# A change to a kernel

A Trainium2 kernel in Tile. Each change is traced through the code before it is run; then its result is given, and at the end why.

## The inputs

From the reference program:

~~~python
D_MODEL = 1024
BATCH = 1
SEQ = 512
DEPTH = 2
DEC_BATCH = 1
DEC_SEQ = 64
PAST_LEN = 256
CHUNK = 64
N_META = 16
D_RNN = D_MODEL
N_RNN_BLOCKS = 8
RNN_BLOCK = D_RNN // N_RNN_BLOCKS
CONV_W = 4
LRU_C = 8.0
N_HEADS = 8
HEAD_DIM = D_MODEL // (2 * N_HEADS)
V_DIM = 2 * HEAD_DIM
QK_W = N_HEADS * 2 * HEAD_DIM
D_ATT = N_HEADS * V_DIM
IN_COLS = 2 * D_RNN + 2 * QK_W + 2 * D_ATT + 2 * D_MODEL
Q_BLOCK = 128
ROPE_THETA = 10000.0
EPS = 1e-6
kernel_name = "hawk_diffattn_gated_stream_step"
F32 = jnp.float32
_drawn_inputs = setup_inputs
def setup_inputs(seed: int = 0) -> dict:
    key = jax.random.key(seed)
    ks = jax.random.split(key, 32)
    def nrm(k, shape, scale):
        return jax.random.normal(k, shape, F32) * scale
    u = jax.random.uniform(ks[12], (DEPTH, D_RNN), F32, 0.9, 0.999)
    return {
        "x_prompt": nrm(ks[0], (BATCH, SEQ, D_MODEL), 1.0),
        "x_sample": nrm(ks[1], (DEC_BATCH, DEC_SEQ, D_MODEL), 1.0),
        "cache_k": nrm(ks[2], (DEPTH, DEC_BATCH, PAST_LEN, N_HEADS, 2, HEAD_DIM), 1.0),
        "cache_v": nrm(ks[3], (DEPTH, DEC_BATCH, PAST_LEN, N_HEADS, V_DIM), 1.0),
        "state_conv": nrm(ks[4], (DEPTH, DEC_BATCH, CONV_W - 1, D_RNN), 1.0),
        "state_rnn": nrm(ks[5], (DEPTH, DEC_BATCH, D_RNN), 0.5),
        "meta_tokens": nrm(ks[6], (N_META, D_MODEL), 1.0),
        "norm_w": 1.0 + nrm(ks[7], (DEPTH, D_MODEL), 0.01),
        "w_in": nrm(ks[8], (DEPTH, D_MODEL, IN_COLS), D_MODEL ** -0.5),
        "conv_w": nrm(ks[9], (DEPTH, CONV_W, D_RNN), CONV_W ** -0.5),
        "conv_b": nrm(ks[10], (DEPTH, D_RNN), 0.01),
        "w_rg": nrm(ks[11], (DEPTH, N_RNN_BLOCKS, RNN_BLOCK, RNN_BLOCK), RNN_BLOCK ** -0.5),
        "b_rg": nrm(ks[13], (DEPTH, D_RNN), 0.01),
        "w_ig": nrm(ks[14], (DEPTH, N_RNN_BLOCKS, RNN_BLOCK, RNN_BLOCK), RNN_BLOCK ** -0.5),
        "b_ig": nrm(ks[15], (DEPTH, D_RNN), 0.01),
        "lru_lambda": jnp.log(u) - jnp.log1p(-u),
        "lambda_q1": nrm(ks[16], (DEPTH, HEAD_DIM), 0.1),
        "lambda_k1": nrm(ks[17], (DEPTH, HEAD_DIM), 0.1),
        "lambda_q2": nrm(ks[18], (DEPTH, HEAD_DIM), 0.1),
        "lambda_k2": nrm(ks[19], (DEPTH, HEAD_DIM), 0.1),
        "subln_w": 1.0 + nrm(ks[20], (DEPTH, V_DIM), 0.01),
        "w_proj_rnn": nrm(ks[21], (DEPTH, D_RNN, D_MODEL), D_RNN ** -0.5),
        "w_proj_att": nrm(ks[22], (DEPTH, D_ATT, D_MODEL), D_ATT ** -0.5),
        "w_out": nrm(ks[23], (DEPTH, D_MODEL, D_MODEL), D_MODEL ** -0.5),
        "final_norm_w": 1.0 + nrm(ks[24], (D_MODEL,), 0.01),
    }
def setup_inputs(seed=0):
    import zlib
    import numpy as np
    out = dict(_drawn_inputs(seed))
    spreads = {}
    factors = {'norm_w': 4.846,
     'b_rg': 8.0,
     'b_ig': 8.0,
     'lambda_q2': 2.682,
     'lambda_k2': 8.0,
     'subln_w': 8.0,
     'final_norm_w': 32.409,
     'cache_k': 8.0,
     'cache_v': 8.0,
     'conv_b': 4.622}
    for name, (base, spread) in spreads.items():
        noise = np.random.default_rng([zlib.crc32(name.encode()), seed]).standard_normal(out[name].shape)
        drawn = base * np.exp(spread * noise) if base else spread * noise
        out[name] = __import__('jax').numpy.asarray(drawn.astype(out[name].dtype))
    for name, factor in factors.items():
        out[name] = (out[name] * factor).astype(out[name].dtype)
    return out
~~~

## The kernel

This version passes the check below.

~~~python
import math
from contextlib import ExitStack
import numpy as np
import concourse.bass as bass
import concourse.tile as tile
from concourse import mybir
from concourse._compat import with_exitstack
import concourse._compat as _compat
def _warn_once_fixed(msg, *args, **kwargs):
    kwargs.pop("level", None)
    pass
_compat.warn_once_per_call_stack = _warn_once_fixed
_compat.log.warn_once_per_call_stack = _warn_once_fixed
try:
    import concourse.bass as _b
    _b.log.warn_once_per_call_stack = _warn_once_fixed
except Exception:
    pass
FT = mybir.dt.float32
FR = mybir.dt.float32r
BF = mybir.dt.bfloat16
I32 = mybir.dt.int32
AF = mybir.ActivationFunctionType
OP = mybir.AluOpType
AX = mybir.AxisListType
D = 1024
DEPTH = 2
NS, NM, NF = 64, 16, 512
T = NS + NM + NF
PAST = 256
NH = 8
KT = 8
EPS = 1e-6
XR, ZR, QO, KO, VO, ZA, GR, GA = [i * 1024 for i in range(8)]
TW = 596
ARENA = 46
POOL_LO = {("Z", 0), ("Z", 1), ("A", 0)}
MASKED = -3.0e38
def f32(ap):
    return ap.bitcast(FT)
def type_segments(l, c0, n):
    bounds = ((0, 64, "S"), (64, 80, "M"), (80, T, "F")) if l == 0 else ((0, 16, "M"), (16, 80, "S"), (80, T, "F"))
    out = []
    for a, b, t in bounds:
        lo, hi = max(a, c0), min(b, c0 + n)
        if lo < hi:
            out.append((lo, hi - lo, t, lo - a))
    return out
CANON = {"S": 0, "M": 64, "F": 80}
def canon_segments(l, c0, n):
    if l == 0:
        return [(c0, n, c0)]
    return [(a, m, CANON[t] + i) for a, m, t, i in type_segments(l, c0, n)]
def order_rnn():
    return ("ga0 ga1 ga2 ga3 ga4 ga5 ga6 ga7 xr0 zr0 xr1 zr1 xr2 zr2 xr3 zr3 xr4 zr4 pa0 pa1 xr5 zr5 pa2 "
            "xr6 zr6 pa3 xr7 zr7 pa4 pa5 pa6 pa7").split()
def block_order(l):
    out = [f"{x}{h}" for h in range(NH) for x in "ABVZ"] + order_rnn()
    for nm in ("gr", "pr") + (("out",) if l < DEPTH - 1 else ("outa", "outb")):
        out += [f"{nm}{j}" for j in range(KT)]
    return out
BLOCKS = [(l, nm) for l in range(DEPTH) for nm in block_order(0)]
@with_exitstack
def tile_kernel(ctx, tc, I, O):
    nc = tc.nc
    V, S, P, PE, SY = nc.vector, nc.scalar, nc.gpsimd, nc.tensor, nc.sync
    ctx.enter_context(tc.manual_schedule())
    def pool(name, **kw):
        return tc.tile_pool(name=name, bufs=1, reuse_waits="tile", **kw)
    cn = ctx.enter_context(pool("cn"))
    wp = ctx.enter_context(pool("wp"))
    sm = ctx.enter_context(pool("sm"))
    ar = ctx.enter_context(pool("ar"))
    dr = ctx.enter_context(tc.tile_pool(name="dr", bufs=1, space=bass.MemoryType.DRAM))
    ps = ctx.enter_context(pool("ps", space=bass.MemoryType.PSUM))
    def blk(name, dt=FT, w=T):
        return ar.tile([128, w], dt, name=name, tag="blk", bufs=ARENA)
    def ps_d():
        return ps.tile([128, 512], FT, name="pd", bufs=2)
    def ps_t():
        return ps.tile([128, 512], FT, name="pt", bufs=3)
    def ps_s():
        return ps.tile([128, 2, 512], FT, name="pss")
    def ps_o():
        return ps.tile([128, 512], FT, name="po")
    def small(name, n, dt=FT, bufs=2):
        return sm.tile([128, n], dt, name=name, bufs=bufs)
    seq, index = [], {}
    def add(key, *loads):
        index[key] = len(seq)
        seq.append(loads)
    for l in range(DEPTH):
        for nm in block_order(l):
            add((l, nm), I["w"][BLOCKS.index((l, nm.replace("outa", "out").replace("outb", "out")))])
    names = {n: k for k, n in index.items()}
    stg, wt = {}, {}
    def wdma(n):
        if n < len(seq):
            stg[n] = []
            for src in seq[n]:
                t = wp.tile([128, KT, 128], FT, name="stg", bufs=4)
                SY.dma_start(t, src)
                stg[n].append(t)
    def wparts(piece):
        n, q = divmod(piece, 2)
        k = slice(4 * q, 4 * q + 4)
        yield stg[n][0][:, k], wt[n][0][:, k], wt[n][1][:, k]
    def whi(piece):
        n, q = divmod(piece, 2)
        if n < len(seq):
            if q == 0:
                wt[n] = [wp.tile([128, KT, 128], FR, name=x, bufs=3) for x in ("wh", "wl")]
            for src, hi, lo in wparts(piece):
                S.activation(hi, src, AF.Copy)
    def wlo(piece, E=V):
        if piece < 2 * len(seq):
            for src, hi, lo in wparts(piece):
                E.tensor_tensor(lo, src, f32(hi), op=OP.subtract)
    deferred = []
    def later(f):
        deferred.append(f)
    def flush():
        fs = deferred[:]
        deferred.clear()
        for f in fs:
            f()
    def after_units(n, f):
        later(f if n == 1 else lambda: after_units(n - 1, f))
    active = []
    def step():
        for g in list(active):
            try:
                next(g)
            except StopIteration:
                active.remove(g)
    upto = {}
    def ahead(f, last, *x):
        for i in range(upto[f], last + 1):
            f(i, *x)
        upto[f] = max(upto[f], last + 1)
    def dense(key, xs, evac, cols, hook=None, banks=(ps_d, ps_d), within=None):
        n = index[key]
        single = len(cols) == 1
        ahead(wdma, n + 3 + single)
        wh, wl = wt[n]
        xh, xl = xs
        for hf, (c0, m) in enumerate(cols):
            p = banks[hf]()
            i = 0
            for k in range(KT):
                for a, b in ((wh, xh), (wh, xl), (wl, xh)):
                    PE.matmul(p[:, :m], a[:, k], b[k][:, c0:c0 + m], start=(i == 0), stop=(i == 23))
                    i += 1
                if within and (hf, k) == (1, 3):
                    within()
            flush()
            if hook:
                hook(hf)
            evac(hf, c0, m, p)
            step()
            if single:
                ahead(whi, 2 * n + 5)
            ahead(wlo, 2 * n + (5 if single else hf + 3), P if (key[1][0], hf) in POOL_LO and key[1][1] != "0" else V)
            ahead(whi, 2 * n + (6 if single else hf + 4))
        del wt[n]
    ALL = [(0, 296), (296, 296)]
    def live(l):
        return ALL if l == 0 else [(16, 288), (304, 288)]
    prm = cn.tile([128, 218], FT, name="prm")
    S.dma_start(prm[:, :16], I["prm"][:, :16])
    ones = cn.tile([128, 128], FT, name="ones")
    V.memset(ones, 1.0)
    xk = [blk("xk") for _ in range(KT)]
    for n in range(2):
        stg[n] = [wp.tile([128, KT, 128], FT, name="stg", bufs=4)]
    for k in range(KT):
        if k % 2 == 0:
            SY.dma_start(stg[0][0][:, k:k + 2], seq[0][0][:, k:k + 2])
        SY.dma_start(xk[k], I["x"][k])
        if k % 2 == 0:
            SY.dma_start(stg[1][0][:, k:k + 2], seq[1][0][:, k:k + 2])
    wdma(2)
    ident = cn.tile([128, 128], FT, name="ident")
    SY.dma_start(ident, I["ident"])
    wdma(3)
    rcs = cn.tile([128, 2, T], FT, name="rcs")
    rc, rs = rcs[:, 0], rcs[:, 1]
    rb = cn.tile([128, T], FT, name="rb")
    def load_rope(l, q):
        q.dma_start(rcs, I["rope"][l])
    load_rope(0, SY)
    SY.dma_start(prm[:, 16:], I["prm"][:, 16:])
    lamin = blk("lamin", w=512).rearrange("p (a l d) -> p a l d", a=4, l=DEPTH)
    SY.dma_start(lamin, bass.AP(tensor=I["lam"].tensor, offset=I["lam"].offset, ap=[[0, 128], [1, 512]]))
    msk = cn.tile([128, 416], BF, name="msk")
    SY.dma_start(msk, I["msk"])
    MAGIC = 0x5F3759DF
    def rsqrt(x, n, E=V):
        y = small("ny", 8)[:, :n]
        a = small("na", 8)[:, :n]
        b = small("nb", 8)[:, :n]
        E.tensor_scalar(y.bitcast(I32), x.bitcast(I32), -0.5, float(MAGIC), op0=OP.mult, op1=OP.add)
        E.tensor_scalar(b, x, -0.5, None, op0=OP.mult)
        for _ in range(3):
            E.tensor_tensor(a, y, y, op=OP.mult)
            E.tensor_tensor(a, a, b, op=OP.mult)
            if E is V:
                E.scalar_tensor_tensor(y, a, 1.5, y, op0=OP.add, op1=OP.mult)
            else:
                E.tensor_scalar(a, a, 1.5, None, op0=OP.add)
                E.tensor_tensor(y, y, a, op=OP.mult)
        return y
    TILES = [(80 + 128 * i, 128) for i in range(4)] + [(0, 80)]
    def rstd(ss, n=5, E=V):
        v = small("v5", 5)[:, :n]
        E.tensor_scalar(v, ss, 1.0 / D, EPS, op0=OP.mult, op1=OP.add)
        return rsqrt(v, n, E)
    def sums(xs, tiles, p=None, between=None):
        p = p or ps_t()
        for t, (c, n) in enumerate(tiles):
            for i, x in enumerate(xs):
                PE.matmul(p[:n, t:t + 1], x[:, c:c + n], ones[:, 0:1], start=(i == 0), stop=(i == len(xs) - 1))
        full = [t for t, (c, n) in enumerate(tiles) if n == 128]
        assert full == list(range(len(full)))
        if len(full) == len(tiles):
            return rstd(p[:, :len(tiles)], len(tiles))
        ss = small("ssl", 5)[:, :len(tiles)]
        V.memset(ss, 1.0)
        V.tensor_copy(ss[:, :len(full)], p[:, :len(full)])
        for t in range(len(full), len(tiles)):
            n = tiles[t][1]
            V.tensor_copy(ss[:n, t:t + 1], p[:n, t:t + 1])
        if between:
            between()
        return rstd(ss, len(tiles))
    def set_rb(y, E=V, pm=None):
        pf = ps_t()
        pm = (pm or ps_t())[:, 128:208]
        for t, (c, n) in enumerate(TILES):
            dg = sm.tile([128, 128], FT, name="dg", bufs=5)
            E.tensor_scalar(dg[:n, :n], ident[:n, :n], y[:n, t:t + 1], None, op0=OP.mult)
            p = pf[:, 128 * t:128 * t + 128] if t < 4 else pm[:, :n]
            PE.matmul(p, ones[:n, :], dg[:n, :n], start=True, stop=True)
        S.activation(rb[:, 80:], pf, AF.Copy)
        S.activation(rb[:, :80], pm[:, :80], AF.Copy)
    def scale_rope():
        V.tensor_tensor(rc, rc, rb, op=OP.mult)
        V.tensor_tensor(rs, rs, rb, op=OP.mult)
    hsp = [[I["x"][k] for k in range(KT)], dr.tile([KT, 128, T], FT, name="hsp1")]
    hb = cn.tile([128, 32], FT, name="hb")
    spc = cn.tile([128, 2, 16], FT, name="spc")
    lm = cn.tile([128, 8], FT, name="lm")
    def norm_w(l, j): return prm[:, 8 * l + j:8 * l + j + 1]
    def conv_w(l, k, j): return prm[:, 16 + 32 * l + 8 * k + j:16 + 32 * l + 8 * k + j + 1]
    def conv_b(l, j): return prm[:, 80 + 8 * l + j:80 + 8 * l + j + 1]
    def state_rnn(l, j): return prm[:, 144 + 8 * l + j:144 + 8 * l + j + 1]
    def state_conv(l, k, j): return prm[:, 160 + 24 * l + 8 * k + j:160 + 24 * l + 8 * k + j + 1]
    def half_brg(l, j): return hb[:, 8 * l + j:8 * l + j + 1]
    def half_big(l, j): return hb[:, 16 + 8 * l + j:16 + 8 * l + j + 1]
    def sp_m4(l, j): return spc[:, 0, 8 * l + j:8 * l + j + 1]
    def sp_p2(l, j): return spc[:, 1, 8 * l + j:8 * l + j + 1]
    def neg_lam(l): return lm[:, 4 + l:5 + l]
    def sub_w(l): return lm[:, 6 + l:7 + l]
    lam_init = [0.8 - 0.6 * math.exp(-0.3 * l) for l in range(DEPTH)]
    def parameter_steps():
        yield
        lsc = blk("lsc", w=64)
        for l in range(DEPTH):
            for c in range(2):
                V.scalar_tensor_tensor(lsc, lamin[:, 2 * c, l], 1.0, lamin[:, 2 * c + 1, l], op0=OP.mult, op1=OP.mult,
                                       accum_out=lm[:, 2 * c + l:2 * c + l + 1])
        sp = blk("sp", w=64).rearrange("p (a b) -> p a b", a=4)
        lamb = prm[:, 128:144]
        S.activation(lm[:, 0:4], lm[:, 0:4], AF.Exp)
        S.activation(sp[:, 0], lamb, AF.Abs)
        S.activation(sp[:, 0], sp[:, 0], AF.Exp, scale=-1.0)
        P.tensor_tensor(lm[:, 4:6], lm[:, 2:4], lm[:, 0:2], op=OP.subtract)
        for l in range(DEPTH):
            P.tensor_scalar(lm[:, 4 + l:5 + l], lm[:, 4 + l:5 + l], -lam_init[l], None, op0=OP.add)
            P.tensor_scalar(lm[:, 6 + l:7 + l], prm[:, 208 + l:209 + l], 0.5 * (1.0 - lam_init[l]), None, op0=OP.mult)
        for _ in range(8):
            yield
        V.tensor_scalar(sp[:, 1], sp[:, 0], 2.0, None, op0=OP.add)
        V.reciprocal(sp[:, 1], sp[:, 1])
        V.tensor_tensor(sp[:, 0], sp[:, 0], sp[:, 1], op=OP.mult)
        yield
        V.tensor_tensor(sp[:, 1], sp[:, 0], sp[:, 0], op=OP.mult)
        V.tensor_scalar(sp[:, 2], sp[:, 1], 2.0 / 17, 2.0 / 15, op0=OP.mult, op1=OP.add)
        for c in (13, 11, 9, 7, 5, 3, 1):
            yield
            V.tensor_tensor(sp[:, 2], sp[:, 2], sp[:, 1], op=OP.mult)
            V.tensor_scalar(sp[:, 2], sp[:, 2], 2.0 / c, None, op0=OP.add)
        yield
        V.tensor_tensor(sp[:, 2], sp[:, 2], sp[:, 0], op=OP.mult)
        V.tensor_scalar(sp[:, 3], lamb, -1.0, 0.0, op0=OP.mult, op1=OP.max)
        V.tensor_tensor(sp[:, 2], sp[:, 2], sp[:, 3], op=OP.add)
        yield
        V.tensor_scalar(spc[:, 0], sp[:, 2], -4.0, None, op0=OP.mult)
        V.tensor_scalar(spc[:, 1], sp[:, 2], 2.0, None, op0=OP.mult)
        V.tensor_scalar(hb, prm[:, 96:128], 0.5, None, op0=OP.mult)
    def split(x, c0=0, name="s", hi_in=None, lo_in=None):
        hi, lo = (hi_in or blk)(name + "h", FR), (lo_in or blk)(name + "l", FR)
        S.activation(hi[:, c0:], x[:, c0:], AF.Copy)
        later(lambda: V.tensor_tensor(lo[:, c0:], x[:, c0:], f32(hi[:, c0:]), op=OP.subtract))
        return hi, lo
    hwh, hwl = [blk("hwh", FR) for _ in range(KT)], [blk("hwl", FR) for _ in range(KT)]
    first, second = [ps_d(), ps_d()], ps_s()
    banks = [first, [second[:, 0], second[:, 1]]]
    idle = sm.tile([128, 1], FT, name="idle")
    S.activation(idle, ones[:, :1], AF.Copy)
    po = ps_o()
    for _ in range(10):
        PE.matmul(po[:, :128], ones, ones, start=True, stop=True)
    acc0 = blk("acc")
    for n in range(2):
        wt[n] = [wp.tile([128, KT, 128], FR, name=x, bufs=3) for x in ("wh", "wl")]
    def first_parts(n, k):
        kk = slice(k, k + 2)
        S.activation(wt[n][0][:, kk], stg[n][0][:, kk], AF.Copy)
        V.tensor_tensor(wt[n][1][:, kk], stg[n][0][:, kk], f32(wt[n][0][:, kk]), op=OP.subtract)
    def third_parts():
        wlo(4)
        wlo(5, P)
    for k in range(KT):
        if k % 2 == 0:
            first_parts(0, k)
        S.activation(hwh[k], xk[k], AF.Copy, scale=norm_w(0, k))
        V.scalar_tensor_tensor(hwl[k], xk[k], norm_w(0, k), f32(hwh[k]), op0=OP.mult, op1=OP.subtract)
        if k % 2 == 0:
            first_parts(1, k)
        sq = acc0 if k == 0 else blk("sq")
        S.activation(sq, xk[k], AF.Square)
        if k:
            V.tensor_tensor(acc0, acc0, sq, op=OP.add)
        for n in range(2):
            for i, (a, b) in enumerate(((0, hwh), (0, hwl), (1, hwh))):
                for hf, (c0, m) in enumerate(ALL):
                    PE.matmul(banks[n][hf][:, :m], wt[n][a][:, k], b[k][:, c0:c0 + m], start=(k == 0 and i == 0),
                              stop=(k == KT - 1 and i == 2))
    xk = None
    whi(4)
    whi(5)
    pm0 = ps_t()
    y0 = sums([acc0], TILES, pm0, third_parts)
    del wt[0], wt[1]
    wdma(4)
    upto.update({wdma: 5, wlo: 6, whi: 6})
    def head_steps(l, h, at, shared, QF, KF, kcv, vT, gate, oa):
        AM, qlz, vt, vm = shared
        n_keys = 336 if l == 0 else 320
        kc, cv = kcv[:, :PAST], kcv[:, PAST:].rearrange("p (t e) -> p t e", t=2)
        ks = [at.tile([128, PAST + T], FR, name=f"ks{c}") for c in range(2)]
        qs = [blk(f"qs{c}", FR) for c in range(2)]
        a, b = slice(0, 64), slice(64, 128)
        for c, own in enumerate((a, b)):
            S.activation(ks[c][own, :PAST], kc[own], AF.Copy)
        def cache_lows():
            V.tensor_tensor(ks[0][b, :PAST], kc[a], f32(ks[0][a, :PAST]), op=OP.subtract)
            V.tensor_tensor(ks[1][a, :PAST], kc[b], f32(ks[1][b, :PAST]), op=OP.subtract)
        later(cache_lows)
        yield
        def build(c):
            own, oth = (a, b) if c == 0 else (b, a)
            S.activation(ks[c][own, PAST:], KF[own, :T], AF.Copy)
            S.activation(qs[c][own], QF[own, :T], AF.Copy, scale=0.125)
            S.activation(qs[c][oth], QF[own, :T], AF.Copy, scale=0.125)
            def lows():
                V.tensor_tensor(ks[c][oth, PAST:], KF[own, :T], f32(ks[c][own, PAST:]), op=OP.subtract)
                V.scalar_tensor_tensor(qlz[c][own], QF[own, :T], 0.125, f32(qs[c][own]), op0=OP.mult, op1=OP.subtract)
            later(lows)
        Z = at.tile([128, 2, 5], FT, name="Z", bufs=2)
        ss = at.tile([128, 5], FT, name="ss", bufs=2)
        P.memset(Z, 1.0)
        P.memset(ss, 1.0)
        AT, PT, pcs = {}, {}, {}
        def scores(p, slot, c, q0, nq, k0, n, mask):
            nn = max(n, 256)
            PE.matmul(p[:nq, slot, :nn], qs[c][:, q0:q0 + nq], ks[c][:, k0:k0 + nn], start=True, stop=False)
            if mask == "S":
                PE.matmul(p[:nq, slot, :n], msk[:, :80], msk[:, 80:80 + n], start=False, stop=False)
            PE.matmul(p[:nq, slot, :nn], qlz[c][:, q0:q0 + nq], ks[c][:, k0:k0 + nn], start=False, stop=True)
        def combine(i, nq, n):
            rz = at.tile([128, 1], FT, name="rz", bufs=2)
            V.reciprocal(rz[:nq], Z[:nq, 1, i:i + 1])
            V.scalar_tensor_tensor(rz[:nq], rz[:nq], neg_lam(l)[:nq], Z[:nq, 0, i:i + 1], op0=OP.mult, op1=OP.mult)
            AT[i] = blk("AT")
            if i == 4:
                P.memset(AT[i][:, n:384], 0.0)
            p0, p1 = pcs[i, 0], pcs[i, 1]
            V.scalar_tensor_tensor(AT[i][:nq, :n], p1[:nq, :n], rz[:nq], p0[:nq, :n], op0=OP.mult, op1=OP.add)
            if i < 4:
                later(lambda: S.activation(AM[:, i, :NM], AT[i][:, :NM], AF.Copy))
        def S_step(i, c=None):
            if i < 4:
                q0, nq, k0, n, mask = 80 + 128 * i, 128, PAST + 64, 16 + 128 * (i + 1), "F"
            else:
                q0, nq, k0, n, mask = 0, 80, 0, n_keys, "S" if l == 0 else None
            p = ps_s()
            nm = at.tile([128, 2], FT, name="nm", bufs=2)
            if c is None:
                for cc in range(2):
                    scores(p, cc, cc, q0, nq, k0, n, mask)
                if mask == "F":
                    V.memset(p[:64, :, n - 64:n], MASKED)
                V.tensor_reduce(nm[:nq], p[:nq, :, :n], axis=AX.X, op=OP.max, negate=True)
                for cc in range(2):
                    pcs[i, cc] = blk("P")
                    S.activation(pcs[i, cc][:nq, :n], p[:nq, cc, :n], AF.Exp, bias=nm[:nq, cc:cc + 1],
                                 accum_out=Z[:nq, cc, i:i + 1])
                later(lambda: combine(i, nq, n))
            else:
                scores(p, 0, c, q0, nq, k0, 264, None)
                scores(p, 1, c, q0, nq, k0 + 264, 264, None)
                V.memset(p[:64, 1, 200:264], MASKED)
                V.tensor_reduce(nm[:, :1], p[:, :, :264], axis=AX.XY, op=OP.max, negate=True)
                pcs[i, c] = blk("P")
                S.activation(pcs[i, c][:, :528].rearrange("p (a b) -> p a b", a=2), p[:, :, :264], AF.Exp,
                             bias=nm[:, :1], accum_out=Z[:, c, i:i + 1])
                if c == 1:
                    later(lambda: combine(i, 128, 528))
        def T_step(i):
            n = 128 * (i + 1)
            V.transpose(AB[:, 2 * i * (i + 1):2 * (i + 1) * (i + 2)].rearrange("p a b -> p (a b)"), AT[i][:, 16:16 + n])
        def T_sample():
            A = AT[4]
            pa = ps_t()
            for j in range(3):
                PE.transpose(pa[:, 80 * j:80 * j + 80], A[:80, 128 * j:128 * (j + 1)], ident[:80, :80])
            PT[4] = at.tile([128, 3, 80], FT, name="PT4")
            S.activation(PT[4].rearrange("p a b -> p (a b)"), pa[:, :240], AF.Copy)
        def PV_step(i, p):
            nq = 128 if i < 4 else 80
            if i < 4:
                j0 = i * (i + 1) // 2
                o = p[:, :128]
                PE.matmul(o, PM, vm[:, i], start=True, stop=False)
                for j in range(i + 1):
                    PE.matmul(o, PT[0][:, j0 + j], vt[:, j], start=False, stop=(j == i))
            else:
                t = PT[4]
                for j in range(2):
                    PE.matmul(p[:nq, :128], t[:, j], cv[:, j], start=(j == 0), stop=False)
                PE.matmul(p[:nq, :128], t[:, 2], vt[:, 4], start=False, stop=True)
            S.activation(oraw[:nq, i], p[:nq, :128], AF.Copy)
            sq = at.tile([128, 128], FT, name="sq")
            S.activation(sq[:nq], oraw[:nq, i], AF.Square, accum_out=ss[:nq, i:i + 1])
        build(0)
        yield
        build(1)
        yield
        S_step(3, 0)
        yield
        S_step(3, 1)
        kv = at.tile([128, 19, 32], FT, name="kv")
        kvd = dr.tile([608, 128], FT, name=f"kv{l}{h}")
        V.transpose(kv.rearrange("p a b -> p (a b)"), vT)
        SY.dma_start(O["new_k"][l, h], KF[:, :T])
        SY.dma_start(O["new_v"][l, h], vT[:, :T])
        yield
        S_step(2)
        yield
        for g in range(4):
            r = slice(32 * g, 32 * g + 32)
            SY.dma_start(kvd.rearrange("(b i) c -> i b c", i=32)[:, :, r], kv[r])
        S_step(1)
        AB = at.tile([128, 40, 32], FT, name="AB")
        T_step(3)
        yield
        S_step(0)
        T_step(2)
        yield
        SY.dma_start(vt[:, 0:4], kvd[80:T].rearrange("(j p) e -> p j e", p=128))
        SY.dma_start(vt[:80, 4], kvd[:80])
        for i in range(4):
            SY.dma_start(vm[32 * i:32 * i + NM, i], kvd[64:80])
        S_step(4)
        T_step(1)
        yield
        T_step(0)
        yield
        PM = at.tile([128, 128], FT, name="PM")
        pm = ps_t()
        PE.transpose(pm[:, :128], AM.rearrange("p a b -> p (a b)"), ident)
        S.activation(PM, pm[:, :128], AF.Copy)
        pd = dr.tile([32, 40, 4, 32], FT, name=f"pd{l}{h}")
        for g in range(4):
            SY.dma_start(pd[:, :, g], AB[32 * g:32 * g + 32])
        T_sample()
        yield
        PT[0] = at.tile([128, 10, 128], FT, name="PT")
        for g in range(4):
            SY.dma_start(PT[0][32 * g:32 * g + 32], pd.rearrange("r (j m) q t -> r j m (q t)", m=4)[:, :, g])
        yield
        yield
        yield
        oraw = at.tile([128, 5, 128], FT, name="oraw")
        P.memset(oraw[64:, 4], 0.0)
        PV_step(3, ps_o())
        PV_step(2, ps_t())
        yield
        PV_step(1, ps_o())
        PV_step(0, ps_t())
        yield
        PV_step(4, ps_t())
        rz0 = at.tile([128, 5], FT, name="rz0", bufs=2)
        V.reciprocal(rz0, Z[:, 0])
        yield
        v = at.tile([128, 5], FT, name="vv", bufs=2)
        P.tensor_tensor(v, ss, rz0, op=OP.mult)
        P.tensor_tensor(v, v, rz0, op=OP.mult)
        P.tensor_scalar(v, v, 1.0 / 128, EPS, op0=OP.mult, op1=OP.add)
        y = rsqrt(v, 5, P)
        P.tensor_tensor(y, y, rz0, op=OP.mult)
        yield
        on = oraw
        P.tensor_tensor(on[:, 0:4], oraw[:, 0:4], y[:, 0:4].unsqueeze(2).to_broadcast([128, 4, 128]), op=OP.mult)
        P.tensor_scalar(on[:80, 4], oraw[:80, 4], y[:80, 4:5], None, op0=OP.mult)
        yield
        yield
        yield
        ob = at.tile([128, 20, 32], FT, name="ob")
        V.transpose(ob.rearrange("p a b -> p (a b)"), on.rearrange("p a b -> p (a b)"))
        yield
        od = dr.tile([32, 20, 4, 32], FT, name=f"od{l}{h}")
        for g in range(4):
            SY.dma_start(od[:, :, g], ob[32 * g:32 * g + 32])
        yield
        zg = gate()
        o = oa[h] = blk("oa")
        c0 = 0 if l == 0 else 16
        ov = od.rearrange("r (i a) q t -> r i a (q t)", a=4)
        for g in range(4):
            SY.dma_start(o[32 * g:32 * g + 32, 80:].rearrange("r (i t) -> r i t", t=128), ov[:, :4, g])
        SY.dma_start(o[:, c0:80], ov[:, 4, :, :80 - c0].rearrange("r a t -> a r t"))
        yield
        yield
        V.scalar_tensor_tensor(o[:, c0:], o[:, c0:], sub_w(l), zg[:, c0:], op0=OP.mult, op1=OP.mult)
    def head(l, h, at, shared, hw, oa, hook, after):
        kcv = at.tile([128, 512], FT, name="kcv", bufs=3)
        SY.dma_start(kcv, I["cache"][l, h])
        vT, zt, zg = [None] * 3
        xc, xs, QK = {}, {}, {}
        def evac_qk(x):
            def evac(hf, c0, m, p):
                if hf == 0:
                    xc[x], xs[x] = blk("xc", w=608), blk("xs")
                for a, n, cc in canon_segments(l, c0, m):
                    V.tensor_tensor(xc[x][:, cc:cc + n], p[:, a - c0:a - c0 + n], rc[:, a:a + n], op=OP.mult)
                    V.tensor_tensor(xs[x][:, cc:cc + n], p[:, a - c0:a - c0 + n], rs[:, a:a + n], op=OP.mult)
                if hf == 1:
                    after_units(1, swap)
            def swap():
                r = blk("xr")
                for g in range(4):
                    SY.dma_start(r[32 * (g ^ 1):32 * (g ^ 1) + 32, :T], xs[x][32 * g:32 * g + 32, :T])
                P.memset(xc[x][:, T:], 0.0)
                def rotated():
                    QK[x] = xc[x]
                    P.tensor_tensor(xc[x][:, :T], xc[x][:, :T], r[:, :T], op=OP.add)
                after_units(1, rotated)
            return evac
        evac_a, evac_b = evac_qk(0), evac_qk(1)
        def evac_v(hf, c0, m, p):
            nonlocal vT
            if hf == 0:
                vT = blk("vT", w=608)
                P.memset(vT[:, T:], 0.0)
            for a, n, cc in canon_segments(l, c0, m):
                V.tensor_tensor(vT[:, cc:cc + n], p[:, a - c0:a - c0 + n], rb[:, a:a + n], op=OP.mult)
        def evac_z(hf, c0, m, p):
            nonlocal zt, zg
            if hf == 0:
                zt, zg = blk("zt"), blk("zg")
            silu(zt, zg, c0, m, p)
        if l == 0 and h == 0:
            held = []
            def rb_now():
                set_rb(y0, V, pm0)
                evac_v(*held[0])
                scale_rope()
            def hold(*x):
                held.append(x)
                if len(held) == 1:
                    ahead(whi, 7)
                    ahead(wlo, 6)
                    active.append(parameter_steps())
                else:
                    evac_v(*x)
            dense((l, f"V{h}"), hw, hold, ALL, None, (ps_o, ps_t), rb_now)
            for i, (c0, m) in enumerate(ALL):
                evac_a(i, c0, m, banks[0][i])
            for i, (c0, m) in enumerate(ALL):
                evac_b(i, c0, m, banks[1][i])
        elif hook:
            held = []
            def hold(hf, c0, m, p):
                held.append((hf, c0, m, p))
            def evac_ab(hf, c0, m, p):
                hold(hf, c0, m, p)
                if hf == 0:
                    after()
                    for x in held[:2]:
                        evac_a(*x)
                else:
                    for x in held[2:]:
                        evac_b(*x)
            dense((l, f"A{h}"), hw, hold, ALL, hook)
            two = ps_s()
            dense((l, f"B{h}"), hw, evac_ab, ALL, None, (lambda: two[:, 0], lambda: two[:, 1]))
            dense((l, f"V{h}"), hw, evac_v, ALL)
        else:
            dense((l, f"A{h}"), hw, evac_a, ALL)
            dense((l, f"B{h}"), hw, evac_b, ALL)
            dense((l, f"V{h}"), hw, evac_v, ALL)
        def evac_zs(hf, *x):
            evac_z(hf, *x)
            if hf == 1:
                active.append(head_steps(l, h, at, shared, QK[0], QK[1], kcv, vT, lambda: zg, oa))
        dense((l, f"Z{h}"), hw, evac_zs, live(l), None, (ps_o, ps_t) if l == 0 and h == 0 else (ps_d, ps_d))
    def silu(zt, zg, c0, m, p):
        cs = slice(c0, c0 + m)
        V.tensor_tensor(zt[:, cs], p[:, :m], rb[:, cs], op=OP.mult)
        S.activation(zg[:, cs], zt[:, cs], AF.Tanh, scale=0.5)
        later(lambda: V.scalar_tensor_tensor(zg[:, cs], zg[:, cs], 1.0, zt[:, cs], op0=OP.add, op1=OP.mult))
    def rnn_steps(l, j, xb, zg, orr, NSt, rp):
        def rblk(name, dt=FT):
            return rp.tile([128, TW], dt, name=name, tag="r", bufs=9)
        gw = rp.tile([128, 2, 128], FT, name="gw", bufs=2)
        SY.dma_start(gw, I["gw"][l, j])
        xc = rblk("xc")
        P.tensor_scalar(xc, xb[:, 0:TW], conv_w(l, 0, j), conv_b(l, j), op0=OP.mult, op1=OP.add)
        P.tensor_copy(NSt[:, 0, j:24:8], xb[:, 528:531])
        P.tensor_copy(NSt[:, 1, j:24:8], xb[:, 595:598])
        for k in range(1, 4):
            yield
            V.scalar_tensor_tensor(xc, xb[:, k:k + TW], conv_w(l, k, j), xc, op0=OP.mult, op1=OP.add)
        yield
        gh = rp.tile([128, 2, 128], FR, name="gh", bufs=2)
        gl = rp.tile([128, 2, 128], FR, name="gl", bufs=2)
        xh, xl = rblk("xh", FR), rblk("xl", FR)
        S.activation(xh, xc, AF.Copy)
        S.activation(gh, gw, AF.Copy)
        P.tensor_tensor(gl, gw, f32(gh), op=OP.subtract)
        yield
        V.tensor_tensor(xl, xc, f32(xh), op=OP.subtract)
        yield
        tg = []
        for g, bias in ((0, half_brg(l, j)), (1, half_big(l, j))):
            p = ps_s()
            for i, (w, x) in enumerate(((gh, xh), (gh, xl), (gl, xh))):
                for hf in range(2):
                    PE.matmul(p[:, hf, :298], w[:, g], x[:, 298 * hf:298 * hf + 298], start=(i == 0), stop=(i == 2))
            t = rblk(f"tg{g}")
            S.activation(t.rearrange("p (a b) -> p a b", a=2), p[:, :, :298], AF.Tanh, bias=bias, scale=0.5)
            tg.append(t)
            yield
        v, u = tg
        e, q, a = rblk("e"), rblk("q"), v
        S.activation(e, v, AF.Exp, bias=sp_m4(l, j), scale=sp_m4(l, j))
        S.activation(v, v, AF.Tanh, bias=sp_p2(l, j), scale=sp_p2(l, j))
        S.activation(q, v, AF.Sqrt)
        V.scalar_tensor_tensor(u, u, 1.0, xc, op0=OP.add, op1=OP.mult)
        yield
        V.scalar_tensor_tensor(a, e, 1.0, v, op0=OP.add, op1=OP.mult)
        P.tensor_scalar(a, a, -1.0, 1.0, op0=OP.mult, op1=OP.add)
        yield
        V.scalar_tensor_tensor(e, e, 1.0, q, op0=OP.add, op1=OP.mult)
        yield
        V.scalar_tensor_tensor(u, e, 0.5, u, op0=OP.mult, op1=OP.mult)
        hs = e
        yield
        V.tensor_tensor_scan(hs[:, 0:528], a[:, 0:528], u[:, 0:528], 0.0, op0=OP.mult, op1=OP.add)
        V.tensor_tensor_scan(hs[:, 531:595], a[:, 531:595], u[:, 531:595], state_rnn(l, j), op0=OP.mult, op1=OP.add)
        P.tensor_copy(NSt[:, 0, 24 + j:25 + j], hs[:, 527:528])
        P.tensor_copy(NSt[:, 1, 24 + j:25 + j], hs[:, 594:595])
        yield
        o = orr[j] = rp.tile([128, T], FT, name="or", bufs=4) if j < 4 else blk("or")
        for c, n, t0 in (((0, 64, 531), (64, 528, 0)) if l == 0 else ((16, 64, 531), (80, 512, 16))):
            V.scalar_tensor_tensor(o[:, c:c + n], hs[:, t0:t0 + n], 0.5, zg[:, c:c + n], op0=OP.mult, op1=OP.mult)
    def split_steps(xs, out, c0, name, per=1, elsewhere=()):
        for i in range(KT):
            out[i] = split(xs[i], c0, name, *elsewhere[2 * i:2 * i + 2])
            xs[i] = None
            if i % per == per - 1:
                yield
    hw = (hwh, hwl)
    hook = after = None
    for l in range(DEPTH):
        last = l == DEPTH - 1
        lc0 = 0 if l == 0 else 16
        oa, orr = [None] * KT, [None] * KT
        oas, ors = [None] * KT, [None] * KT
        ats = ExitStack()
        at = ats.enter_context(pool(f"at{l}"))
        AM = at.tile([128, 4, 32], FT, name="AM")
        qlz = [at.tile([128, T], FR, name=f"qlz{c}") for c in range(2)]
        vt = at.tile([128, 5, 128], FT, name="vt")
        vm = at.tile([128, 4, 128], FT, name="vm")
        for x in (AM, f32(qlz[0][64:]), f32(qlz[1][:64]), vt[64:, 4], vm):
            P.memset(x, 0.0)
        shared = (AM, qlz, vt, vm)
        for h in range(NH):
            head(l, h, at, shared, hw, oa, hook, after)
            hook = after = None
        tga = [None] * KT
        ready, rp, rps = [], None, ExitStack()
        NSt = None
        def chains():
            done, since = 0, 99
            while done < KT:
                since += 1
                if ready and since >= 4:
                    active.append(rnn_steps(l, *ready.pop(0), orr, NSt, rp))
                    done, since = done + 1, 0
                yield
        for nm in order_rnn():
            j = int(nm[2:])
            if nm.startswith("ga"):
                def evac(hf, c0, m, p):
                    if hf == 0:
                        tga[j] = blk("tg")
                    cs = slice(c0, c0 + m)
                    V.tensor_tensor(tga[j][:, cs], p[:, :m], rb[:, cs], op=OP.mult)
                    S.activation(tga[j][:, cs], tga[j][:, cs], AF.Tanh, scale=0.5)
                dense((l, nm), hw, evac, live(l))
            elif nm.startswith("pa"):
                if nm == "pa0":
                    assert all(x is not None for x in oas)
                    flush()
                    oax = ([x[0] for x in oas], [x[1] for x in oas])
                    oas = None
                def evac(hf, c0, m, p):
                    cs = slice(c0, c0 + m)
                    V.scalar_tensor_tensor(tga[j][:, cs], tga[j][:, cs], 1.0, p[:, :m], op0=OP.add, op1=OP.mult)
                dense((l, nm), oax, evac, live(l))
            elif nm.startswith("xr"):
                base = {"M": 3, "F": 19, "S": 534}
                xb = blk("xb", w=600)
                P.memset(xb[:, 0:3], 0.0)
                P.memset(xb[:, 598:600], 0.0)
                for k in range(3):
                    P.tensor_copy(xb[:, 531 + k:532 + k], state_conv(l, k, j))
                def evac(hf, c0, m, p):
                    for a, n, ty, i in type_segments(l, c0, m):
                        V.tensor_tensor(xb[:, base[ty] + i:base[ty] + i + n], p[:, a - c0:a - c0 + n], rb[:, a:a + n],
                                        op=OP.mult)
                dense((l, nm), hw, evac, ALL)
            else:
                zt, zg = None, None
                def evac(hf, c0, m, p):
                    nonlocal_z(hf)
                    silu(zz[0], zz[1], c0, m, p)
                zz = [None, None]
                def nonlocal_z(hf):
                    if hf == 0:
                        zz[0], zz[1] = blk("zt"), blk("zg")
                dense((l, nm), hw, evac, live(l))
                ready.append((j, xb, zz[1]))
            if rp is None and not active:
                ats.close()
                rp = rps.enter_context(pool(f"rp{l}"))
                NSt = rp.tile([128, 2, 32], FT, name="NSt")
                active.append(chains())
                active.append(split_steps(oa, oas, lc0, "oa", 1, [
                    lambda n, dt, i=i: rp.tile([128, T], dt, name=f"{n}{i}") for i in range(3)]))
        del oax
        tgr = [None] * KT
        stage = 0
        for j in range(KT):
            def evac(hf, c0, m, p):
                if hf == 0:
                    tgr[j] = blk("tg")
                cs = slice(c0, c0 + m)
                V.tensor_tensor(tgr[j][:, cs], p[:, :m], rb[:, cs], op=OP.mult)
                S.activation(tgr[j][:, cs], tgr[j][:, cs], AF.Tanh, scale=0.5)
            dense((l, f"gr{j}"), hw, evac, live(l))
            if stage == 0 and not active:
                stage = 1
                SY.dma_start(O["states"][l], NSt)
                active.append(split_steps(orr, ors, lc0, "or", 2, [
                    lambda n, dt: rp.tile([128, TW], dt, name=n, tag="r", bufs=9)[:, :T]] * 8))
        assert stage == 1
        assert not active
        flush()
        orx = ([x[0] for x in ors], [x[1] for x in ors])
        mh, ml = [], []
        for j in range(KT):
            def evac(hf, c0, m, p):
                if hf == 0:
                    mh.append(blk("mh", FR))
                    ml.append(blk("ml", FR))
                cs = slice(c0, c0 + m)
                x, y = tgr[j], tga[j]
                V.scalar_tensor_tensor(x[:, cs], x[:, cs], 1.0, p[:, :m], op0=OP.add, op1=OP.mult)
                V.tensor_tensor(y[:, cs], x[:, cs], y[:, cs], op=OP.add)
                S.activation(mh[j][:, cs], y[:, cs], AF.Copy, scale=0.5)
                lo = (lambda y, hi, lo: lambda: V.scalar_tensor_tensor(lo, y, 0.5, f32(hi), op0=OP.mult, op1=OP.subtract))(
                    y[:, cs], mh[j][:, cs], ml[j][:, cs])
                later(lo)
            dense((l, f"pr{j}"), orx, evac, live(l))
        flush()
        rps.close()
        acc = blk("acc")
        if not last:
            load_rope(l + 1, SY)
        hos = {}
        def load_h(part, j):
            if j == KT:
                part, j = part + 1, 0
            if part < (2 if last else 1):
                hos[part, j] = blk("ho")
                c0, m = ((16, 320), (336, 256))[part] if last else (0, T)
                SY.dma_start(hos[part, j][:, c0:c0 + m], hsp[l][j][:, c0:c0 + m])
        load_h(0, 0)
        if not last:
            hwh, hwl = [], []
            for j in range(KT):
                load_h(0, j + 1)
                hn = blk("hn")
                def evac(hf, c0, m, p):
                    place = {"S": 16, "M": 0, "F": 80}
                    for a, n, ty, i in type_segments(0, c0, m):
                        d = place[ty] + i
                        V.tensor_tensor(hn[:, d:d + n], p[:, a - c0:a - c0 + n], hos[0, j][:, a:a + n], op=OP.add)
                    if hf == 0:
                        hwh.append(blk("hwh", FR))
                        hwl.append(blk("hwl", FR))
                    cs = slice(c0, c0 + m)
                    S.activation(hwh[j][:, cs], hn[:, cs], AF.Copy, scale=norm_w(l + 1, j))
                    lo = (lambda lo, x, hi, j: lambda: V.scalar_tensor_tensor(
                        lo, x, norm_w(l + 1, j), f32(hi), op0=OP.mult, op1=OP.subtract))(
                        hwl[j][:, cs], hn[:, cs], hwh[j][:, cs], j)
                    later(lo)
                    if hf == 1:
                        SY.dma_start(hsp[l + 1][j], hn)
                        if j == 0:
                            S.activation(acc, hn, AF.Square)
                        else:
                            sq = blk("sq")
                            S.activation(sq, hn, AF.Square)
                            (P if j < KT - 1 else V).tensor_tensor(acc, acc, sq, op=OP.add)
                dense((l, f"out{j}"), (mh, ml), evac, ALL)
            flush()
            hw = (hwh, hwl)
            yy = []
            def after():
                set_rb(yy[0])
                scale_rope()
            def hook(hf, acc=acc):
                if hf == 0:
                    yy.append(sums([acc], TILES))
        else:
            fin = ctx.enter_context(pool("fin"))
            Y = fin.tile([128, 5, D], FT, name="Y")
            fw = prm[:, 210:218]
            parts = [(16, 320, [(0, 80), (1, 208), (4, 16)]), (336, 256, [(2, 336), (3, 464)])]
            def to_tokens(j, x, tiles):
                p = ps_t()
                for i, (t, c) in enumerate(tiles):
                    n = 64 if t == 4 else 128
                    PE.transpose(p[:n, 128 * i:128 * (i + 1)], x[:, c:c + n], ident)
                t = tiles[0][0]
                S.activation(Y[:, t:t + 2, 128 * j:128 * (j + 1)], p[:, :256].rearrange("p (a b) -> p a b", b=128), AF.Copy)
                if len(tiles) == 3:
                    V.tensor_copy(Y[:64, 4, 128 * j:128 * (j + 1)], p[:64, 256:384])
            def token_step(j, x, tiles):
                to_tokens(j, x, tiles)
                yield
            def scale_out(t, y, i, E, q, c):
                n = 64 if t == 4 else 128
                if E is S:
                    S.activation(Y[:n, t, c], Y[:n, t, c], AF.Copy, scale=y[:n, i:i + 1])
                else:
                    E.tensor_scalar(Y[:n, t, c], Y[:n, t, c], y[:n, i:i + 1], None, op0=OP.mult)
                dst = O["y_prompt"][0, 128 * t:128 * (t + 1), c] if t < 4 else O["y_sample"][0][:, c]
                q.dma_start(dst, Y[:n, t, c])
            def first_out(xs, tiles):
                yield
                y = sums(xs, [(c, 64 if t == 4 else 128) for t, c in tiles])
                yield
                for i, (t, c) in enumerate(tiles):
                    scale_out(t, y, i, V, SY, slice(0, D))
                    yield
            for part, (c0, m, tiles) in enumerate(parts):
                acc = blk("acc")
                xs = [acc]
                for j in range(KT):
                    load_h(part, j + 1)
                    hn, hx = blk("hn"), blk("hx")
                    def evac(hf, c0, m, p):
                        cs = slice(c0, c0 + m)
                        V.tensor_tensor(hn[:, cs], p[:, :m], hos[part, j][:, cs], op=OP.add)
                        V.tensor_scalar(hx[:, cs], hn[:, cs], fw[:, j:j + 1], None, op0=OP.mult)
                        if j == 0:
                            S.activation(acc[:, cs], hn[:, cs], AF.Square)
                        else:
                            sq = blk("sq")
                            S.activation(sq[:, cs], hn[:, cs], AF.Square)
                            if j < KT - 1:
                                P.tensor_tensor(acc[:, cs], acc[:, cs], sq[:, cs], op=OP.add)
                            else:
                                xs.append(sq)
                    dense((l, f"out{'ab'[part]}{j}"), (mh, ml), evac, [(c0, m)])
                    if part == 0 or j < KT - 1:
                        active.append(token_step(j, hx, tiles))
                if part == 0:
                    active.append(first_out(xs, tiles))
            y = sums(xs, [(c, 128) for t, c in tiles])
            to_tokens(KT - 1, hx, tiles)
            for g in range(2):
                c = slice(512 * g, 512 * g + 512)
                scale_out(2, y, 0, V, SY, c)
                scale_out(3, y, 1, S, S, c)
_OUTS = [("y_prompt", (1, 512, 1024)), ("y_sample", (1, 64, 1024)), ("new_k", (DEPTH, NH, 128, T)),
         ("new_v", (DEPTH, NH, 128, T)), ("states", (DEPTH, 128, 2, 32))]
def _constants():
    half = 32
    inv = (np.float32(1.0) / np.power(np.float32(10000.0), np.arange(half, dtype=np.float32) / np.float32(half),
                                      dtype=np.float32)).astype(np.float32)
    pos = np.concatenate([NM + PAST + np.arange(NS), np.arange(NM + NF)]).astype(np.float32)
    ang = (inv[:, None] * pos[None, :]).astype(np.float32)
    rope = np.stack([np.tile(np.cos(ang), (4, 1)), np.tile(np.sin(ang), (4, 1))]).astype(np.float32)
    rope[1].reshape(2, 2, 32, -1)[:, 1] *= np.float32(-1.0)
    order = np.concatenate([np.arange(NS, NS + NM), np.arange(NS), np.arange(NS + NM, T)])
    rope = np.stack([rope, rope[:, :, order]]).transpose(0, 2, 1, 3)
    msk = np.zeros((128, 416), np.float32)
    msk[0, 0:64] = -3.0e38
    msk[1, 64:80] = -3.0e38
    msk[0, 80 + 320:80 + 336] = 1.0
    msk[1, 80:80 + 320] = 1.0
    return {"ident": np.eye(128, dtype=np.float32), "rope": rope, "msk": msk.astype(mybir.dt.np(BF))}
def _layout(inputs):
    x = {k: np.asarray(v) for k, v in inputs.items()}
    def channels(a):
        return a.reshape(-1, 8, 128).transpose(2, 0, 1).reshape(128, -1)
    def block(l, nm):
        j = int(nm[-1])
        src = {"pa": "w_proj_att", "pr": "w_proj_rnn", "ou": "w_out"}.get(nm[:2], "w_in")
        base = {"A": QO, "B": KO, "V": VO, "Z": ZA, "ga": GA, "xr": XR, "zr": ZR, "gr": GR}.get(nm[:-1], 0)
        c = base + 128 * j
        return x[src][l][:, c:c + 128].reshape(KT, 128, 128).transpose(1, 0, 2)
    tokens = np.concatenate([x["x_sample"][0], x["meta_tokens"], x["x_prompt"][0]])
    ck = x["cache_k"][:, 0].transpose(0, 2, 3, 4, 1).reshape(DEPTH, NH, 128, PAST)
    cv = x["cache_v"][:, 0].transpose(0, 2, 1, 3).reshape(DEPTH, NH, 2, 128, 128).transpose(0, 1, 3, 2, 4)
    prm = [channels(x[n]) for n in ("norm_w", "conv_w", "conv_b", "b_rg", "b_ig", "lru_lambda", "state_rnn", "state_conv")]
    return {
        "x": tokens.T.reshape(KT, 128, T),
        "w": np.stack([block(l, nm) for l, nm in BLOCKS]),
        "cache": np.concatenate([ck, cv.reshape(DEPTH, NH, 128, 256)], axis=3),
        "prm": np.concatenate(prm + [x["subln_w"].T, channels(x["final_norm_w"])], axis=1),
        "gw": np.stack([x["w_rg"], x["w_ig"]], axis=3),
        "lam": np.stack([x[n] for n in ("lambda_q1", "lambda_k1", "lambda_q2", "lambda_k2")]).reshape(1, -1),
    }
def kernel(**inputs):
    import concourse.bacc as bacc
    from concourse.bass_utils import run_bass_kernel_spmd as run
    nc = bacc.Bacc("TRN2", target_bir_lowering=False, num_devices=1)
    arrays, I, O = {}, {}, {}
    data = _layout(inputs)
    data.update(_constants())
    for name, a in data.items():
        a = np.ascontiguousarray(a)
        arrays[f"in_{name}_dram"] = a
        I[name] = nc.dram_tensor(f"in_{name}_dram", a.shape, mybir.dt.from_np(a.dtype), kind="ExternalInput").ap()
    for name, shape in _OUTS:
        O[name] = nc.dram_tensor(f"out_{name}_dram", shape, FT, kind="ExternalOutput").ap()
    with tile.TileContext(nc) as tc:
        tile_kernel(tc, I, O)
    r = run(nc, [arrays], core_ids=[0])
    o = {name: r.results[0][f"out_{name}_dram"].reshape(shape) for name, shape in _OUTS}
    tokens = {n: o[n].transpose(0, 3, 1, 2)[:, None] for n in ("new_k", "new_v")}
    states = o["states"][..., :24].reshape(DEPTH, 128, 2, 3, KT).transpose(2, 0, 3, 4, 1).reshape(2, DEPTH, 1, 3, 1024)
    ends = o["states"][..., 24:].transpose(2, 0, 3, 1).reshape(2, DEPTH, 1, 1024)
    out = [o["y_prompt"], o["y_sample"]]
    for t, c in enumerate((slice(NS, T), slice(0, NS))):
        k, v = tokens["new_k"][:, :, c], tokens["new_v"][:, :, c]
        out += [k.reshape(k.shape[:4] + (2, 64)), v, states[t], ends[t]]
    return tuple(np.ascontiguousarray(a) for a in out)
~~~

## The check

Each version is built for the chip and then run in the instruction-level simulator with its race detector on. The run must end, and the outputs must be finite and agree with the reference within bounds. A version can fail by a data race, a semaphore race, a deadlock, NaN or inf, wrong values, a read of memory that it has not written, or a refusal by the build. The simulator fills memory that was never written with NaN and refuses most reads of bytes that still belong to an earlier tile. Tile gives a tile its slot at its first write; tiles of one tag take their slots in the order in which the code first writes them, while other ready work may be reordered; a deadlock over slots is found when the kernel is built. The race detector takes semaphore waits and drains, with what follows from them, as order. Queue order serves between TensorE's matmuls and transposes, except in the row-tile case below; on another engine it does not order a compute instruction's write after an earlier compute instruction's read, whatever the distance. It also counts as data races, when nothing orders them, two engines on one PSUM bank and 32-partition quadrant, reads included; two matmuls from different row tiles of one tiling mode into one bank and quadrant; and two Pool instructions in which different Q7 cores both read or both write the same 16 partitions, the cores being counted from each operand's start partition. A wait on an engine's compute instruction covers its earlier compute instructions. Most reads of SBUF or PSUM bytes last written under another tensor's name are refused, padding included.

## Change 1, to the kernel above

~~~diff
--- before.py
+++ after.py
@@ -450,6 +450,7 @@
         yield
         S_step(3, 0)
         yield
+        yield
         S_step(3, 1)
         kv = at.tile([128, 19, 32], FT, name="kv")
         kvd = dr.tile([608, 128], FT, name=f"kv{l}{h}")
@@ -492,16 +493,16 @@
             SY.dma_start(PT[0][32 * g:32 * g + 32], pd.rearrange("r (j m) q t -> r j m (q t)", m=4)[:, :, g])
         yield
         yield
-        yield
         oraw = at.tile([128, 5, 128], FT, name="oraw")
         P.memset(oraw[64:, 4], 0.0)
+        PV_step(4, ps_t())
+        yield
         PV_step(3, ps_o())
         PV_step(2, ps_t())
         yield
         PV_step(1, ps_o())
         PV_step(0, ps_t())
         yield
-        PV_step(4, ps_t())
         rz0 = at.tile([128, 5], FT, name="rz0", bufs=2)
         V.reciprocal(rz0, Z[:, 0])
         yield
@@ -515,7 +516,6 @@
         on = oraw
         P.tensor_tensor(on[:, 0:4], oraw[:, 0:4], y[:, 0:4].unsqueeze(2).to_broadcast([128, 4, 128]), op=OP.mult)
         P.tensor_scalar(on[:80, 4], oraw[:80, 4], y[:80, 4:5], None, op0=OP.mult)
-        yield
         yield
         yield
         ob = at.tile([128, 20, 32], FT, name="ob")
@@ -544,6 +544,9 @@
             def evac(hf, c0, m, p):
                 if hf == 0:
                     xc[x], xs[x] = blk("xc", w=608), blk("xs")
+                    if l and x == 0:
+                        for y in (xc[x], xs[x]):
+                            P.memset(y[:, 64:80], 0.0)
                 for a, n, cc in canon_segments(l, c0, m):
                     V.tensor_tensor(xc[x][:, cc:cc + n], p[:, a - c0:a - c0 + n], rc[:, a:a + n], op=OP.mult)
                     V.tensor_tensor(xs[x][:, cc:cc + n], p[:, a - c0:a - c0 + n], rs[:, a:a + n], op=OP.mult)
@@ -604,12 +607,12 @@
                 else:
                     for x in held[2:]:
                         evac_b(*x)
-            dense((l, f"A{h}"), hw, hold, ALL, hook)
+            dense((l, f"A{h}"), hw, hold, live(l), hook)
             two = ps_s()
             dense((l, f"B{h}"), hw, evac_ab, ALL, None, (lambda: two[:, 0], lambda: two[:, 1]))
             dense((l, f"V{h}"), hw, evac_v, ALL)
         else:
-            dense((l, f"A{h}"), hw, evac_a, ALL)
+            dense((l, f"A{h}"), hw, evac_a, live(l))
             dense((l, f"B{h}"), hw, evac_b, ALL)
             dense((l, f"V{h}"), hw, evac_v, ALL)
         def evac_zs(hf, *x):
~~~

### Trace

1. Hunks in order.
 - `head_steps`: one extra `yield` between `S_step(3, 0)` and `S_step(3, 1)`.
 - One `yield` dropped before `oraw`; `PV_step(4, ps_t())` moves ahead of `PV_step(3, ...)` with its own `yield`. This touches tags `oraw`, `pt`, `po`, `ss`, `Z`.
 - One `yield` dropped between `on` and `ob`.
 - `evac_qk`: at layer 1, for x == 0, `P.memset` of columns 64:80 of `xc` and `xs` (tag `blk`).
 - Both dense calls for `A{h}` use `live(l)`: at layer 1 `[(16, 288), (304, 288)]`.

2. Columns at layer 1. `canon_segments(1, 16, 288)` gives S 16..80 to 0..64 and F 80..304 to 80..304; the second half gives 304..592. Columns 64:80 (M) are left to the memsets. `swap` reads `xs[...][:, :T]`, and `T:` of `xc` is zeroed later, so all 608 columns of `xc` are written under their own name. `hold` carries c0 and m with each bank, so the replay in `evac_ab` agrees.

3. Does a zero M query spoil anything? `S_step(4)` has rows 64..80 with zero scores, so Exp gives 1 and Z is 320: finite. At layer 1 only `:80 - c0` = 64 tokens of tile 4 reach `o`. Values hold. The memsets are 4-byte writes to SBUF on Pool, which is legal.

4. Clock of a head. `dense` calls `step()` once per half, and a head has four dense calls, so 8 units separate heads. `evac_zs` appends the generator just before `step()`, so step 0 of head h+1 runs in unit 8 of head h, and step 0 of head h+2 in unit 16. `step()` takes older generators first.

5. Old numbering by yields: 0 `ks` caches, 1 `Z`/`ss` memsets and `build(0)`, 2 `build(1)`, 3 S(3,0), 4 S(3,1), 5 S(2), 6 S(1), 7 S(0), 8 S(4), 9 T(0), 10 PM, 11 PT, 14 PV3/PV2, 15 PV1/PV0, 16 PV4 and `rz0`, 17 `v`, 18 `on`, 21 `ob`.
 New: 3 S(3,0), 4 empty, 5 S(3,1), 6 S(2), 7 S(1), 8 S(0), 9 S(4), 10 T(0), 11 PM, 12 PT, 14 PV4, 15 PV3/PV2, 16 PV1/PV0, 17 `rz0`, 18 `v`, 19 `on`, 21 `ob`.

6. Shared `vt`, `vm`: the next head's DMAs come at its step 9, unit 17; the last PV reads are at 16. `oraw`: next memset at unit 22, last read at 21. `qlz`: next write is flushed at unit 10, S(4) reads at 9. These remain in order.

7. `ks` has one slot. The next head's first write, `S.activation(ks[c][own, :PAST], ...)`, is unit 8; the old S(4) now reads `ks` at unit 9. Is that a cycle? ACT waits there for PE. PE reaches S(4) with weights already split, a `pd` bank evacuated in unit 7, and `pss` read by S(0)'s earlier Exp. No later ACT result stands in between, so by per-engine order PE can get there and free the slot. This is an inversion, but not by itself a closed circle.

8. `Z` has `bufs=2`: head h+2 writes it at its step 1, unit 17. `V.reciprocal(rz0, Z[:, 0])` is unit 17 of the older generator, traced first. It stays in order.

9. `ss` has `bufs=2` too. Head 0 takes one slot, head 1 the other, and head 2 needs head 0's. Head 2's `P.memset(ss, 1.0)` is at unit 17. Head 0's last reader, `P.tensor_tensor(v, ss, rz0, op=OP.mult)`, was step 17, issued just before it because head 0 is older. It is now step 18, issued after it.

10. Both are on Pool. `ctx.enter_context(tc.manual_schedule())` points to the written order, although its code is not printed. Pool then stands at the memset waiting for the slot of head 0's `ss`; that slot is released only after `v`, which lies behind the memset in the same queue. In that written order nothing on Pool passes it. The circle closes in layer 0 at head 2, whatever the other engines do.

11. Could the pairing miss? Units 16 and 17 are halves of head 3's predecessor and head 3's A block, and every dense there has two columns ranges, so the offset is 16 exactly. The layer 1 changes keep two halves as well.

12. Weighing: the Q trimming and the zeros look sound. The one-step delay pushes the `ss` read past the reuse of its second-next buffer on the same engine, a slot cycle certain under written order and expected when the kernel is built. The `ks` inversion is a second, weaker candidate of the same kind. Forecast: deadlock.

Verdict before the run: it deadlocks (chance of passing: 7 in 100).

### Result

The version deadlocked.

~~~text
DeadlockException: Deadlock detected!
Tile ss_1497 (needed by I-1499, InstMemset from kernel.py::374) is waiting for a slot of tag 'ss' (without tag= or offset=, a tile's tag is its name) of pool 'at0' (bufs=2); all of that tag's slots are held by ss_1007, ss_593.
If the tiles on a line above must be live at the same time, raise bufs= for their tag or give some of them another tag.
  line 970, in kernel: with tile.TileContext(nc) as tc:
~~~

## Trying a fix

Steps 9 and 10 found this fault: `ss_1497` is head 2's tile, whose `InstMemset` I-1499 waits on `at0`'s two slots, held by `ss_593` (head 0) and `ss_1007` (head 1). A third `ss` slot cures it and keeps the new stagger.

~~~diff
--- before.py
+++ after.py
@@ -370,5 +370,5 @@
             later(lows)
         Z = at.tile([128, 2, 5], FT, name="Z", bufs=2)
-        ss = at.tile([128, 5], FT, name="ss", bufs=2)
+        ss = at.tile([128, 5], FT, name="ss", bufs=3)
         P.memset(Z, 1.0)
         P.memset(ss, 1.0)
~~~

With three slots, head 3 first reuses head 0's `ss` at unit 25, long after the read at 18; Pool no longer waits for itself. The slot adds 20 bytes per partition before padding, and roughly 4 KiB look free. `Z` stays ordered at unit 17. The `ks` inversion remains, but PE appears able to reach S(4), and head 1 evidently got past it. A tighter `blk` arena or a later hidden fault is the remaining risk. Chance of passing: 87 in 100.

The patched version passed the check.

The run confirms that a third `ss` slot removes the deadlock and that the `ks` order builds; it does not prove each hunk alone, and the patched version was not run on a chip. The patch cures the fault for the check: Pool's memset no longer needs the slot that a read behind it frees. It adds no order and keeps the whole change, giving up one small slot. The code shows no other place that must be mended.

## Why change 1 failed

The rule, which the message fits: a tile whose tag has no free slot waits until an earlier tile of that tag is released, and the release needs that tile's last reader. Before the change, the older head's `P.tensor_tensor(v, ss, rz0, op=OP.mult)` was its step 17, in the same unit as the younger head's `P.memset(ss, 1.0)`. The older generator is stepped first, so the read stood ahead of the memset on Pool.

On a chip. The build stops while the instructions are being ordered, so no program exists and nothing reaches a chip.

The trace in hindsight. The forecast was right, and by the real cause. Step 9 decided it, with step 10 closing the circle on Pool. One detail is too wide: step 4 gives every head four `dense` calls, but head 0 of layer 0 runs only its `V` and `Z` blocks. Its generator starts in the last half of `Z`, so the spacing of 8 stands.

Step 10 leaned on `tc.manual_schedule()`, whose code is not printed; the message fits the written order. Step 7 judged that the `ks` inversion (new write at unit 8, old `S_step(4)` at 9) is not by itself a closed circle, and the patched version bears this out: it keeps the inversion and passes. Step 12's second candidate therefore falls away. There ACT waits for PE, which can go on, whereas with `ss` Pool waited for an instruction behind its own.

To carry over. When a `yield` or the work between yields is added, removed or moved in staggered generators in a fixed written order, recount for each tag with few slots whether the last reader is still issued before the first write that reuses its slot, above all where both sit on one engine.
